# A change to a kernel

A Trainium2 kernel in Tile. Each change is traced through the code before it is run; then its result is given, and at the end why.

## The inputs

From the reference program:

~~~python
D_MODEL = 1024
BATCH = 1
SEQ = 1024
DEPTH = 2
N_MIXERS = 2
A_HEADS = 8
A_HEAD_DIM = 128
A_WIDTH = A_HEADS * A_HEAD_DIM
A_KV_LATENT = 256
IDX_HEADS = 8
IDX_DIM = 64
TOPK_MAX = 256
Q_BLOCK = 128
A_IN_COLS = A_WIDTH + A_KV_LATENT + IDX_HEADS * IDX_DIM + IDX_DIM + IDX_HEADS + A_WIDTH
B_HEADS = 4
B_WIDTH = 2 * D_MODEL
B_V_DIM = B_WIDTH // B_HEADS
B_QK_DIM = B_V_DIM // 2
B_QK_COLS = 2 * B_HEADS * B_QK_DIM
CONV_WIDTH = 4
CHUNK = 64
B_IN_COLS = B_QK_COLS + B_WIDTH + 2 * B_HEADS + B_WIDTH + B_WIDTH
N_A_LAYERS = (DEPTH + 1) // 2
N_B_LAYERS = DEPTH // 2
DEEPNORM_ALPHA = (2 * DEPTH) ** 0.25
DEEPNORM_BETA = (8 * DEPTH) ** -0.25
NORM_EPS = 1e-5
kernel_name = "dsa_mlstm_interleaved_deepnorm"
_drawn_inputs = setup_inputs
def setup_inputs(seed: int = 0) -> dict:
    key = jax.random.key(seed)
    ks = jax.random.split(key, 20)
    f32 = jnp.float32
    def nrm(k, shape, scale):
        return jax.random.normal(k, shape, f32) * scale
    nA, nB = N_A_LAYERS, N_B_LAYERS
    return {
        "x": nrm(ks[0], (BATCH, SEQ, D_MODEL), 1.0),
        "a_w_in": nrm(ks[1], (nA, D_MODEL, A_IN_COLS), D_MODEL ** -0.5),
        "a_kv_norm_g": 1.0 + nrm(ks[2], (nA, A_KV_LATENT), 0.02),
        "a_w_uk": nrm(ks[3], (nA, A_HEADS, A_HEAD_DIM, A_KV_LATENT), A_KV_LATENT ** -0.5),
        "a_w_uv": nrm(ks[4], (nA, A_HEADS, A_KV_LATENT, A_HEAD_DIM), A_KV_LATENT ** -0.5),
        "a_w_out": nrm(ks[5], (nA, A_WIDTH, D_MODEL), A_WIDTH ** -0.5 * DEEPNORM_BETA),
        "a_ln_g": 1.0 + nrm(ks[6], (nA, D_MODEL), 0.02),
        "a_ln_b": nrm(ks[7], (nA, D_MODEL), 0.02),
        "b_w_in": nrm(ks[8], (nB, D_MODEL, B_IN_COLS), D_MODEL ** -0.5),
        "b_i_bias": nrm(ks[9], (nB, B_HEADS), 0.1),
        "b_f_bias": jnp.linspace(3.0, 6.0, B_HEADS, dtype=f32)[None, :] + nrm(ks[10], (nB, B_HEADS), 0.1),
        "b_conv_w": nrm(ks[11], (nB, CONV_WIDTH, B_QK_COLS), CONV_WIDTH ** -0.5),
        "b_conv_b": nrm(ks[12], (nB, B_QK_COLS), 0.02),
        "b_head_norm_g": 1.0 + nrm(ks[13], (nB, B_HEADS, B_V_DIM), 0.02),
        "b_w_out": nrm(ks[14], (nB, B_WIDTH, D_MODEL), B_WIDTH ** -0.5 * DEEPNORM_BETA),
        "b_ln_g": 1.0 + nrm(ks[15], (nB, D_MODEL), 0.02),
        "b_ln_b": nrm(ks[16], (nB, D_MODEL), 0.02),
    }
def setup_inputs(seed=0):
    import zlib
    import numpy as np
    out = dict(_drawn_inputs(seed))
    spreads = {}
    factors = {'a_kv_norm_g': 8.0,
     'a_ln_g': 2.698,
     'b_i_bias': 200.0,
     'b_conv_b': 47.271,
     'b_head_norm_g': 85.546,
     'b_ln_g': 23.449,
     'b_ln_b': 23.425,
     'a_ln_b': 3.792}
    for name, (base, spread) in spreads.items():
        noise = np.random.default_rng([zlib.crc32(name.encode()), seed]).standard_normal(out[name].shape)
        drawn = base * np.exp(spread * noise) if base else spread * noise
        out[name] = __import__('jax').numpy.asarray(drawn.astype(out[name].dtype))
    for name, factor in factors.items():
        out[name] = (out[name] * factor).astype(out[name].dtype)
    return out
~~~

## The kernel

This version passes the check below. Parts that the changes do not touch are left out, as marked.

~~~python
from contextlib import ExitStack
import numpy as np
import concourse.bacc as bacc
import concourse.bass as bass
import concourse.tile as tile
from concourse import mybir
from concourse._compat import with_exitstack
from concourse.masks import make_identity
F32 = mybir.dt.float32
F32R = mybir.dt.float32r
BF16 = mybir.dt.bfloat16
I32 = mybir.dt.int32
AF = mybir.ActivationFunctionType
OP = mybir.AluOpType
T, D = 1024, 1024
NB = 8
# ... lines 17 to 21 left out
B_H, B_QK, B_V = 4, 256, 512
# ... lines 23 to 25 left out
def trunk(ctx, tc, I, out):
    nc = tc.nc
    PE, DVE, ACT, POOL, SP = nc.tensor, nc.vector, nc.scalar, nc.gpsimd, nc.sync
    consts = ctx.enter_context(tc.tile_pool(name="consts", bufs=1))
    dram = ctx.enter_context(tc.tile_pool(name="dram", bufs=1, space=bass.MemoryType.DRAM))
    ps = ctx.enter_context(tc.tile_pool(name="ps", bufs=1, space=bass.MemoryType.PSUM))
    xp = ctx.enter_context(tc.tile_pool(name="xp", bufs=16))
    wctx = ExitStack()
    wp = wctx.enter_context(tc.tile_pool(name="wp", bufs=3))
    def ps_a(name="pa"):
        return ps.tile([128, 512], F32, name=name, tag="a", bufs=4)
    def ps_y(name="py"):
        return ps.tile([128, 2, 512], F32, name=name, tag="y", bufs=2)
    def slab(name, dt=F32, shape=(128, 1024)):
        return xp.tile(list(shape), dt, name=name, tag="x", bufs=16)
    def f32(ap):
        return ap.bitcast(F32)
    def split_sb(src, h, l, eng=None):
        ACT.activation(h, src, AF.Copy)
        (eng or DVE).tensor_tensor(l, src, f32(h), op=OP.subtract)
    def mm3(o, sh, sl, mh, ml, start, stop):
        PE.matmul(o, lhsT=sh, rhs=mh, start=start, stop=False)
        PE.matmul(o, lhsT=sh, rhs=ml, start=False, stop=False)
        PE.matmul(o, lhsT=sl, rhs=mh, start=False, stop=stop)
    def load_w(src, shape, pool_l=False):
        st = wp.tile(list(shape), F32, name="w_st", tag="st", bufs=2)
# ... lines 52 to 57 left out
    ident = consts.tile([128, 128], F32, name="ident")
# ... lines 59 to 72 left out
    actx = ExitStack()
    ap_ = actx.enter_context(tc.tile_pool(name="ap", bufs=1))
# ... lines 75 to 87 left out
    for k in range(8):
        xs = ap_.tile([128, 1024], F32, name="xs", tag="p", bufs=4)
        st = wp.tile([128, 456], F32, name="w_st", tag="st", bufs=2)
        wh = wp.tile([128, 456], F32R, name="w_h", tag="wh", bufs=3)
        wl = wp.tile([128, 456], F32R, name="w_l", tag="wl", bufs=3)
# ... lines 93 to 108 left out
    def proj_T(src, pool_l=False):
        wh, wl = load_w(src, [128, 8, 128], pool_l)
# ... lines 111 to 157 left out
    def scores(b):
        n = 128 * (b + 1)
        nch = 1 if n <= 512 else 2
        w = n // nch
        for ch in range(nch):
            o = slice(ch * w, ch * w + w)
            for h in range(8):
                a = ps_a("sc")
                q = qs[h][:, b * 128:b * 128 + 128]
                PE.matmul(a[:, :w], lhsT=q, rhs=KH[:, o], start=True, stop=False)
                PE.matmul(a[:, :w], lhsT=q, rhs=KL[:, o], start=False, stop=True)
                if h % 2 == 0:
                    r2 = ap_.tile([128, 2, 512], F32, name="r", tag="z", bufs=2)
                r = r2[:, h % 2, :]
                ACT.activation(r[:, :w], a[:, :w], AF.Relu)
                if h == 0:
                    DVE.tensor_scalar(M[b][:, o], r[:, :w], wcol[:, b, h:h + 1], None, op0=OP.mult)
                else:
                    DVE.scalar_tensor_tensor(M[b][:, o], r[:, :w], wcol[:, b, h:h + 1], M[b][:, o],
                                             op0=OP.mult, op1=OP.add)
        POOL.affine_select(M[b][:, n - 128:n], M[b][:, n - 128:n], pattern=[[-1, 128]],
                           compare_op=OP.is_ge, fill=FILL, base=0, channel_multiplier=1)
# ... lines 180 to 220 left out
    def sel_final(g):
# ... lines 222 to 241 left out
        for i, b in enumerate(blocks):
            w = 128 * (b + 1)
            eq, pf = (wide()[:, :w] for _ in range(2))
# ... lines 245 to 253 left out
    def ckv_a():
        w = [load_w(I["w_ckv"][i], [128, 4, 256], True) for i in range(2)]
        for tp in range(4):
            if tp % 2 == 0:
                ckf.append(ap_.tile([128, 4, 256], F32, name="ckf", tag="z", bufs=2))
            a = ps_a("ck")
            for j in range(2):
                t = slice((2 * tp + j) * 128, (2 * tp + j) * 128 + 128)
                for k in range(8):
                    wh, wl = w[k // 4]
# ... lines 264 to 270 left out
    def ckv_b():
# ... lines 272 to 279 left out
        for tp in range(4):
# ... lines 281 to 286 left out
            for ct in range(2):
                src = at[:, ct * 256:ct * 256 + 256]
# ... lines 289 to 313 left out
    def v_piece(p, i):
        uh, ul = uw[p]
        half, sp = divmod(i, 2)
# ... lines 317 to 319 left out
        vh, vl = V[p][half]
# ... lines 321 to 334 left out
    def q_split(h, eng=POOL):
        qh, ql = slab("qh", F32R), slab("ql", F32R)
# ... lines 337 to 344 left out
    def soft(h, g):
        slope = 2.0 ** -(h + 1)
        qh, ql = qsp[h]
        kh, kl = kT[h]
        P = []
        for b in (2 * g, 2 * g + 1):
# ... lines 351 to 368 left out
            DVE.tensor_tensor_reduce(pv, y[:, :nch, :w],
                                     M[b][:].rearrange("p (a b) -> p a b", a=nch), -slope, 3e38,
                                     op0=OP.add, op1=OP.min, accum_out=mx[:])
            ACT.activation(p[:, :n], p[:, :n], AF.Exp, bias=mx[:, 0:1], scale=-1.0,
# ... lines 373 to 375 left out
            P.append(p)
        PR[h, g] = P
    def attend(h, g):
        P = PR.pop((h, g))
        o = ps_a("po")
        vt = V[h // 2]
        hd = slice((h % 2) * 128, (h % 2) * 128 + 128)
        for jp in range(g + 1):
            a = ps_a("pt")
            last = jp == g
            for j in range(2):
                for e in range(2):
                    if last and j == 1 and e == 0:
                        continue
                    s = (2 * jp + j) * 128
                    PE.transpose(a[:, j * 256 + e * 128:j * 256 + e * 128 + 128],
                                 P[e][:, s:s + 128], ident[:])
            th = ap_.tile([128, 512], F32R, name="pth", tag="th", bufs=4)
            tl = ap_.tile([128, 512], F32R, name="ptl", tag="tl", bufs=4)
            s = slice(0, 256 if last else 512)
            ACT.activation(th[:, s], a[:, s], AF.Copy)
            DVE.tensor_tensor(tl[:, s], a[:, s], f32(th[:, s]), op=OP.subtract)
            if last:
                pf = ap_.tile([128, 128], F32, name="pf", tag="pf", bufs=3)
                ACT.activation(pf[:], a[:, 384:512], AF.Copy)
            for j in range(1 if last else 2):
                st = 2 * jp + j
                vh, vl = (v[:, st % 4, hd] for v in vt[st // 4])
                js = slice(j * 256, j * 256 + 256)
                PE.matmul(o[:, :256], lhsT=vh, rhs=th[:, js], start=st == 0, stop=False)
                PE.matmul(o[:, :256], lhsT=vh, rhs=tl[:, js], start=False, stop=False)
                if last:
                    PE.matmul(o[:, 128:256], lhsT=Vf[h // 2][:, g, hd], rhs=pf[:], start=False, stop=False)
                PE.matmul(o[:, :256], lhsT=vl, rhs=th[:, js], start=False, stop=last)
        t = slice(g * 256, g * 256 + 256)
        DVE.tensor_tensor(og[h][:, t], o[:, :256], og[h][:, t], op=OP.mult)
    for i, b in enumerate((7, 4, 3, 6, 2, 5)):
        scores(b)
# ... lines 414 to 425 left out
    for g, (blocks, on_act) in groups.items():
# ... lines 427 to 435 left out
    steps = [(h, g) for h in range(8) for g in range(4)]
    extra = [[] for _ in steps]
    for h in range(1, 8):
        extra[4 * h - 3] += [lambda h=h: q_split(h), lambda h=h: z_load(h), lambda h=h: k_unit(h)]
    for p in range(1, 4):
        extra[8 * p - 5].append(lambda p=p: load_u(p))
        for i in range(4):
            extra[8 * p - 4 + i].append(lambda p=p, i=i: v_piece(p, i))
    soft(*steps[0])
    soft(*steps[1])
    for i, (h, g) in enumerate(steps):
        if i + 2 < len(steps):
            soft(*steps[i + 2])
        attend(h, g)
        for f in extra[i]:
            f()
    actx.close()
    x2ctx = ExitStack()
    x2p = x2ctx.enter_context(tc.tile_pool(name="x2p", bufs=16))
    lctx = ExitStack()
    lp = lctx.enter_context(tc.tile_pool(name="lp", bufs=1))
    lnA = consts.tile([128, 2, 8], F32, name="lnA")
    SP.dma_start(lnA[:], I["a_lnT"])
    W = []
    for k in range(8):
        st = wp.tile([128, 1024], F32, name="w_st", tag="st", bufs=2)
        SP.dma_start(st[:], I["a_w_out"][k])
        h, l = slab("woh", F32R), slab("wol", F32R)
# ... lines 464 to 471 stand in the diff
        for i in range(2):
            DVE.bn_stats(st[:, i, :], r[:, i * 512:i * 512 + 512])
        DVE.bn_aggr(mv[:], st[:].rearrange("p a b -> p (a b)"))
        DVE.tensor_scalar(mv[:, 1:2], mv[:, 1:2], EPS, None, op0=OP.add)
        rs = rsqrt(mv[:, 1:2], 1, pool, pre + "r")
        return mv, rs
    for b in range(NB):
        t = slice(b * 128, b * 128 + 128)
        xr = lp.tile([128, 1024], F32, name="xr", tag="xr", bufs=1)
        SP.dma_start(xr[:], I["x"][t, :])
        oh = wp.tile([128, 8, 128], F32R, name="oh", tag="wh", bufs=3)
        ol = wp.tile([128, 8, 128], F32R, name="ol", tag="wl", bufs=3)
        for h in range(8):
            split_sb(og[h][:, t], oh[:, h, :], ol[:, h, :], POOL)
        y = ps_y("yo")
        for h, hf in ([(h, hf) for h in range(8) for hf in range(2)] if b < 2 else
                      [(h, hf) for hf in range(2) for h in range(8)]):
                n = slice(hf * 512, hf * 512 + 512)
                mm3(y[:, hf, :], oh[:, h, :], ol[:, h, :], W[h][0][:, n], W[h][1][:, n], h == 0, h == 7)
        r = lp.tile([128, 1024], F32, name="r", tag="r", bufs=2)
        DVE.scalar_tensor_tensor(r[:], xr[:], ALPHA, y[:].rearrange("p a b -> p (a b)"),
                                 op0=OP.mult, op1=OP.add)
        mv, rs = ln_stats(r, lp, "la")
        DVE.tensor_scalar(r[:], r[:], mv[:, 0:1], rs[:, 0:1], op0=OP.subtract, op1=OP.mult)
        SP.dma_start(xh_dram[b], r[:])
        for c4 in range(2):
            a = ps_a("xt")
            for c in range(4):
                PE.transpose(a[:, c * 128:c * 128 + 128], r[:, (c4 * 4 + c) * 128:(c4 * 4 + c) * 128 + 128],
                             ident[:])
            for c in range(4):
# ... lines 503 to 512 stand in the diff
    vb = vctx.enter_context(tc.tile_pool(name="vb", bufs=1, side="right"))
    bp = bctx.enter_context(tc.tile_pool(name="bp", bufs=1, side="right"))
    X_dram = dram.tile([B_H, NB, 128, 2312], F32, name="X_dram")
    qk_dram = dram.tile([B_H, 128, 4, 1024], F32, name="qk_dram")
    G_dram = dram.tile([B_H, NB, 128, 4, 128], F32, name="G_dram")
    D_dram = dram.tile([B_H, 128, 1024], F32, name="D_dram")
    row_dram = dram.tile([2, B_H, 1024], F32, name="row_dram")
    r_dram = dram.tile([NB, 128, 1024], F32, name="r_dram")
    dec_dram = dram.tile([B_H, NB], F32, name="dec_dram")
    conv_w = consts.tile([128, 16, 4], F32, name="conv_w")
    SP.dma_start(conv_w[:], I["conv_w"])
    conv_b = consts.tile([128, 16], F32, name="conv_b")
    SP.dma_start(conv_b[:], I["conv_b"])
    hn_g = consts.tile([128, 16], F32, name="hn_g")
    SP.dma_start(hn_g[:], I["hn_g"])
    bias = consts.tile([36, 1], F32, name="bias")
    SP.dma_start(bias[:], I["if_bias"])
    one_zero = consts.tile([128, 4], F32, name="one_zero")
    POOL.memset(one_zero[:, 0:1], 1.0)
    POOL.memset(one_zero[:, 1:4], 0.0)
    acol = consts.tile([128, NB, B_H], F32, name="acol")
    emcol = consts.tile([128, NB, B_H], F32, name="emcol")
    wscol = consts.tile([128, NB, B_H], F32, name="wscol")
    dec = consts.tile([128, B_H, NB], F32, name="dec")
    GC, GV = [], []
    def gates():
        y = [ps_a("yg") for _ in range(2)]
        for c in range(NB):
            PE.transpose(y[c // 4][:36, (c % 4) * 128:(c % 4) * 128 + 128], GC[0][:, c, :], ident[:])
        li = bp.tile([4, 1024], F32, name="li", tag="li")
        small = consts.tile([4, 2 * NB], F32, name="small")
        for i in range(2):
            ACT.activation(li[:, i * 512:i * 512 + 512], y[i][0:4], AF.Identity, bias=bias[0:4, 0:1])
        R = [bp.tile([36, 1024], F32, name=f"f{i}", tag=f"f{i}") for i in range(5)]
        F = [r[32:36, :] for r in R]
        fx, e, u, d, zz = F
        for i in range(2):
            ACT.activation(fx[:, i * 512:i * 512 + 512], y[i][32:36], AF.Identity,
                           bias=bias[32:36, 0:1])
        ACT.activation(e, fx, AF.Abs)
        ACT.activation(e, e, AF.Exp, scale=-1.0)
        DVE.tensor_scalar(u, e, 1.0, None, op0=OP.add)
        DVE.tensor_scalar(d, u, 1.0, None, op0=OP.subtract)
        ACT.activation(u, u, AF.Ln)
        DVE.scalar_tensor_tensor(zz, d, 0.0, e, op0=OP.is_equal, op1=OP.mult)
        DVE.tensor_scalar(d, d, 1e-30, None, op0=OP.max)
        DVE.reciprocal(d, d)
        DVE.tensor_tensor(u, u, e, op=OP.mult)
        DVE.tensor_tensor(u, u, d, op=OP.mult)
        DVE.tensor_tensor(u, u, zz, op=OP.add)
        lf, m, b, A, keep = (r[0:4, :] for r in R)
        DVE.scalar_tensor_tensor(fx, fx, 0.0, u, op0=OP.min, op1=OP.subtract)
# ... lines 565 to 567 left out
        DVE.tensor_tensor_scan(m, lf, li[:], 0.0, op0=OP.add, op1=OP.max)
        DVE.tensor_tensor_scan(b, keep, lf, 0.0, op0=OP.mult, op1=OP.add)
        DVE.tensor_tensor(A, m, b, op=OP.subtract)
        DVE.tensor_tensor(li[:], li[:], b, op=OP.subtract)
# ... lines 572 to 575 left out
        DVE.tensor_tensor(g.rearrange("p (c t) -> p c t", c=NB), A.rearrange("p (c t) -> p c t", c=NB),
                          mprev[:, :, None].to_broadcast([4, NB, 128]), op=OP.subtract)
        ACT.activation(g, g, AF.Exp, scale=-1.0)
        ACT.activation(m, m, AF.Exp, scale=-1.0)
        dr = small[:, NB:2 * NB]
        DVE.tensor_copy(dr, g.rearrange("p (c t) -> p c t", c=NB)[:, :, 127])
        SP.dma_start(row_dram[0], A)
        SP.dma_start(row_dram[1], g)
        SP.dma_start(dec_dram[:], dr)
        GV.extend([li, m])
    def gate_cols():
        li, m = GV
        a = ps_a("gt")
        for i, src in enumerate((li, m)):
            for c in range(NB):
                PE.transpose(a[:, (i * 8 + c) * 4:(i * 8 + c) * 4 + 4], src[:, c * 128:c * 128 + 128],
                             ident[0:4, 0:4])
        DVE.tensor_copy(acol[:], a[:, 0:32].rearrange("p (c h) -> p c h", c=NB))
        DVE.tensor_copy(emcol[:], a[:, 32:64].rearrange("p (c h) -> p c h", c=NB))
    def gate_tables():
# ... lines 596 to 602 stand in the diff
            POOL.affine_select(Av, Av, pattern=[[0, NB], [1, 128]], compare_op=OP.is_ge, fill=BIG, base=0,
                               channel_multiplier=-1)
            for c in range(NB):
                ACT.activation(Av[:, c, :], Av[:, c, :], AF.Exp, scale=-1.0, bias=acol[:, c, h:h + 1])
# ... lines 607 to 629 stand in the diff
            POOL.memset(G[:, :, 4:32], 0.0)
        h, j0 = divmod(c0, 512)
# ... lines 632 to 647 stand in the diff
            DVE.tensor_tensor(vl[:, :, :, 0:256], yv, f32(vh[:, :, :, 0:256]), op=OP.subtract)
            for j in range(2):
                ACT.activation(vh[:, j, :, 256:258], oz, AF.Copy)
                ACT.activation(vl[:, j, :, 256:258], oz, AF.Copy, scale=0.0)
            for o, v in ((VO, vh), (VO + 516, vl)):
                o += 258 * j0
                SP.dma_start(X_dram[h][2 * tp:2 * tp + 2, :, o:o + 258 * nj].rearrange("b p n -> p b n"),
                             f32(v[:].rearrange("p b j n -> p b (j n)")))
            if nv < n:
                for i in range(2):
# ... lines 658 to 719 stand in the diff
            h, l = ((x[:] if e is None else x[:, e]) for x in g)
            for k in range(4):
                c = slice(k * 128, k * 128 + 128)
                mm3(o, h[:, c], l[:, c], *TT[right, k], k == 0, k == 3)
            return o
        def plus(self, u, p):
# ... lines 726 to 731 stand in the diff
            ACT.activation(self.u1[:], p, AF.Copy)
        def s2(self):
            self.out(0, 0, self.u1[:], self.product(ps_a("p2")[:], "A12", "B21"))
        def s6(self):
            self.u2 = self.plus(self.u1, self.product(ps_a("p6")[:], "S2", "T2"))
        def s5(self):
            self.y = ps_y("ys")
            self.product(self.y[:, 0], "S1", "T1")
        def s7(self):
            self.u3 = self.plus(self.u2, self.product(ps_a("p7")[:], "S3", "T3"))
            self.out(1, 1, self.u3[:], self.y[:, 0])
        def s4(self):
            self.out(1, 0, self.u3[:], self.product(ps_a("p4")[:], "A22", "T4"))
        def s3(self):
            u = self.u2[:]
            DVE.tensor_tensor(u, u, self.product(self.y[:, 1], "S4", "B22"), op=OP.add)
            self.out(0, 1, u, self.y[:, 0])
            self.post()
    def row_tile(name):
        return sp.tile([128, 1024], F32, name=name, tag="y", bufs=5)
    SG = {}
    def o_pair(h, i, n):
        t = SG[h, i] = []
        def out(r, c, a, p):
            if not t:
                t.extend([row_tile("sg"), row_tile("sg")])
            d = t[r][:, c * 512:c * 512 + 512]
            DVE.tensor_tensor(d, a, p, op=OP.add)
            ACT.activation(d, d, AF.Sigmoid)
        return Pair(I["w_o"], 4 * h + 2 * i, n, out, lambda: None)
    def z_pair(h, i, n):
        def out(r, c, a, p):
            t = SG[h, i]
            vt = 2 * i + r
            d = t[r][:, c * 512:c * 512 + 512]
            z = sa.tile([128, 512], F32, name="z", tag="z", bufs=1)
            DVE.tensor_tensor(z[:], a, p, op=OP.add)
            ACT.activation(z[:], z[:], AF.Silu)
            DVE.scalar_tensor_tensor(d, z[:], hn_g[:, 4 * h + vt:4 * h + vt + 1], d,
                                     op0=OP.mult, op1=OP.mult)
        def post():
            for r, t in enumerate(SG.pop((h, i))):
                SP.dma_start(G_dram[h][:, :, 2 * i + r, :].rearrange("c p t -> p c t"),
                             t[:].rearrange("p (c t) -> p c t", c=NB))
        return Pair(I["w_z1"], 4 * h + 2 * i, n, out, post)
    def qk_pair(h, i, n):
        t = []
        def out(r, c, a, p):
            if not t:
                t.extend([row_tile("yq"), row_tile("yq")])
            DVE.tensor_tensor(t[r][:, c * 512:c * 512 + 512], a, p, op=OP.add)
        def post():
            for r, y in enumerate(t):
                w = 4 * h + 2 * i + r
                acc = row_tile("acc")
                ACT.activation(acc[:], y[:], AF.Identity, scale=conv_w[:, w, 3:4], bias=conv_b[:, w:w + 1])
                for j in range(1, 4):
                    DVE.scalar_tensor_tensor(acc[:, j:], y[:, 0:1024 - j], conv_w[:, w, 3 - j:4 - j],
                                             acc[:, j:], op0=OP.mult, op1=OP.add)
# ... lines 791 to 903 stand in the diff
        DVE.tensor_scalar(t_[:], t_[:], ALPHA, None, op0=OP.mult)
# ... lines 905 to 911 stand in the diff
        num = ps_y("num")
        for j in range(2):
            mm3(num[:, j, :258], x[0], x[1], vh[:, j, :], vl[:, j, :], True, c == 0)
        if c:
            Cf, Ch, Cl = ST[h]
            for j in range(2):
                for i in range(2):
                    mm3(num[:, j, :258], x[2 + i], x[4 + i], Ch[:, i, j, :], Cl[:, i, j, :], False, i == 1)
        ACT.activation(hr[:, e, :, :], num[:, :, :258], AF.Copy)
        ACT.activation(num[:, :, :256], num[:, :, :256], AF.Square, accum_out=ss[:, e:e + 1])
    def m_update(h, c):
        x, vh, vl, G = IN[h, c]
        if c == NB - 1:
            return
        if c == 0:
            ST[h] = (mp.tile([128, 2, 2, 258], F32, name="Cf", tag="Cf", bufs=2),
                     mp.tile([128, 2, 2, 258], F32R, name="Ch", tag="Ch", bufs=2),
                     mp.tile([128, 2, 2, 258], F32R, name="Cl", tag="Cl", bufs=2))
        Cf, Ch, Cl = ST[h]
        dc = dec[:, h, c:c + 1]
        for i in range(2):
            u = ps_y("up")
            for j in range(2):
                mm3(u[:, j, :258], x[6 + i], x[8 + i], vh[:, j, :], vl[:, j, :], True, True)
            if c == 0:
                ACT.activation(Cf[:, i], u[:, :, :258], AF.Copy)
            else:
                DVE.scalar_tensor_tensor(Cf[:, i], Cf[:, i], dc, u[:, :, :258], op0=OP.mult, op1=OP.add)
            split_sb(Cf[:, i], Ch[:, i], Cl[:, i])
    def m_den(hp, c, hr, ss):
        den = mp.tile([128, 2], F32, name="den", tag="den", bufs=2)
# ... lines 943 to 946 left out
        DVE.tensor_tensor(den[:], den[:], ss[:], op=OP.add)
        DVE.tensor_scalar(den[:], den[:], 1.0 / B_V, None, op0=OP.mult)
        rs = rsqrt(den[:], 2, mp, "mr")
        for e in range(2):
            ACT.activation(hr[:, e, :, 0:256], hr[:, e, :, 0:256], AF.Copy, scale=rs[:, e:e + 1])
    def m_tail(h, c, hr):
        G = IN.pop((h, c))[3]
        e = h % 2
        at = ps_a("hT")
        for vt in range(4):
            PE.transpose(at[:, vt * 128:vt * 128 + 128],
                         hr[:, e, vt // 2, (vt % 2) * 128:(vt % 2) * 128 + 128], ident[:])
        hT = mp.tile([128, 512], F32, name="hT", tag="hT", bufs=1)
        DVE.tensor_tensor(hT[:], at[:], G[:], op=OP.mult)
        oh = mp.tile([128, 512], F32R, name="oh", tag="oh", bufs=2)
        ol = mp.tile([128, 512], F32R, name="ol", tag="ol", bufs=2)
        split_sb(hT[:], oh[:], ol[:])
        return oh, ol
    def out_mm(y, s, hp, O, ks):
        for k in ks:
            oh, ol = O[k // 4]
            c = slice((k % 4) * 128, (k % 4) * 128 + 128)
            w = W2[8 * hp + k]
            mm3(y[:, :s.stop - s.start], oh[:, c], ol[:, c], w[0][:, s], w[1][:, s], k == 0, k == 7)
    def rsqrt_act(x):
        y = mp.tile([128, 1], F32, name="fry", tag="fry", bufs=2)
        u = mp.tile([128, 1], F32, name="fru", tag="fru", bufs=2)
# ... lines 974 to 977 left out
        DVE.scalar_tensor_tensor(y[:], u[:], 1.5, y[:], op0=OP.add, op1=OP.mult)
        return y
    class Out:
        def __init__(self, hp, b, O):
            self.hp, self.b, self.O = hp, b, O
            cuts = (0, 512, 768, 1024) if hp and b == NB - 1 else (0, 512, 1024)
            self.parts = [slice(cuts[i], cuts[i + 1]) for i in range(len(cuts) - 1)]
            self.r = s4("r")
            SP.dma_start(self.r[:], (r_dram if hp else xh_dram)[b])
            if not hp:
                for t_, op in zip(lnt, (OP.mult, OP.add)):
                    DVE.tensor_tensor(self.r[:], self.r[:], t_[:], op=op)
            else:
                self.st = mp.tile([128, 4, 6], F32, name="fst", tag="fst", bufs=2)
            self.y = {}
        def mm(self, i, ks):
            if i not in self.y:
                self.y[i] = ps_a("yo")
            out_mm(self.y[i], self.parts[i], self.hp, self.O, ks)
            if ks[-1] == 7:
                s, r = self.parts[i], self.r
                DVE.tensor_tensor(r[:, s], r[:, s], self.y[i][:, :s.stop - s.start], op=OP.add)
                if self.hp:
                    for j in range(s.start // 256, s.stop // 256):
                        DVE.bn_stats(self.st[:, j, :], r[:, j * 256:j * 256 + 256])
# ... lines 1003 to 1018 left out
    steps = [(hp, c) for hp in range(2) for c in range(NB)]
    prev = None
    K8 = list(range(8))
    for s, (hp, c) in enumerate(steps):
# ... lines 1023 to 1033 left out
        if s + 1 < len(steps):
            hp1, c1 = steps[s + 1]
# ... lines 1036 to 1041 left out
        O = [m_tail(h, c, hr) for h in (A, Bh)]
# ... lines 1043 to 1096 left out
def kernel(**inputs):
    from concourse.bass_utils import run_bass_kernel_spmd
    nc = bacc.Bacc("TRN2", target_bir_lowering=False, num_devices=1)
    arrays, I = {}, {}
    for name, a in pack(inputs).items():
        arrays[f"in_{name}_dram"] = a
        I[name] = nc.dram_tensor(f"in_{name}_dram", a.shape, mybir.dt.from_np(a.dtype),
# ... lines 1104 to 1109 left out
~~~

## The check

Each version is built for the chip and then run in the instruction-level simulator with its race detector on. The run must end, and the outputs must be finite and agree with the reference within bounds. A version can fail by a data race, a semaphore race, a deadlock, NaN or inf, wrong values, a read of memory that it has not written, or a refusal by the build. The simulator fills memory that was never written with NaN and refuses most reads of bytes that still belong to an earlier tile. Tile gives a tile its slot at its first write; tiles of one tag take their slots in the order in which the code first writes them, while other ready work may be reordered; a deadlock over slots is found when the kernel is built.

## Change 1, to the kernel above

~~~diff
--- before.py
+++ after.py
@@ -464,8 +464,9 @@
         for n in (slice(0, 512), slice(512, 1024)):
             split_sb(st[:, n], h[:, n], l[:, n], POOL)
         W.append((h, l))
-    x1h = [x2p.tile([128, 1024], F32R, name="x1h", tag="x2", bufs=16) for _ in range(8)]
-    x1l = [x2p.tile([128, 1024], F32R, name="x1l", tag="x2", bufs=16) for _ in range(8)]
+    def x2half(name, dt=F32R):
+        return x2p.tile([128, 512], dt, name=name, tag="x2", bufs=32)
+    x1 = [[(x2half("x1h"), x2half("x1l")) for _ in range(2)] for _ in range(8)]
     def ln_stats(r, pool, pre):
         st = pool.tile([128, 2, 6], F32, name=pre + "st", tag=pre + "st", bufs=2)
         mv = pool.tile([128, 2], F32, name=pre + "mv", tag=pre + "mv", bufs=2)
@@ -503,10 +504,11 @@
                 k = c4 * 4 + c
                 s = a[:, c * 128:c * 128 + 128]
                 f = lp.tile([128, 128], F32, name="xf", tag="xf", bufs=2)
-                ACT.activation(x1h[k][:, t], s, AF.Identity, scale=lnA[:, 0, k:k + 1],
+                xh1, xl1 = (v[:, (b % 4) * 128:(b % 4) * 128 + 128] for v in x1[k][b // 4])
+                ACT.activation(xh1, s, AF.Identity, scale=lnA[:, 0, k:k + 1],
                                bias=lnA[:, 1, k:k + 1])
                 DVE.tensor_scalar(f[:], s, lnA[:, 0, k:k + 1], lnA[:, 1, k:k + 1], op0=OP.mult, op1=OP.add)
-                DVE.tensor_tensor(x1l[k][:, t], f[:], f32(x1h[k][:, t]), op=OP.subtract)
+                DVE.tensor_tensor(xl1, f[:], f32(xh1), op=OP.subtract)
     lctx.close()
     qctx.close()
     vctx, bctx = ExitStack(), ExitStack()
@@ -596,7 +598,7 @@
         SP.dma_start(dec[:].rearrange("p h c -> p (h c)"),
                      dec_dram[:].rearrange("h c -> (h c)").partition_broadcast(128))
         for h in range(B_H):
-            Ab = row_tile("Ab")
+            Ab = ci_tile("Ab", F32)
             SP.dma_start(Ab[:], row_dram[0, h].partition_broadcast(128))
             Av = Ab[:].rearrange("p (c t) -> p c t", c=NB)
             DVE.tensor_tensor(wscol[:, :, h], acol[:, :, h], Av[:, :, 127], op=OP.subtract)
@@ -607,23 +609,23 @@
             SP.dma_start(D_dram[h], Ab[:])
         ACT.activation(wscol[:], wscol[:], AF.Exp)
     VO = 1280
-    def v_unit(c0, c1, early, mid=None):
+    def v_unit(c0, c1, on_slabs):
         n = c1 - c0
         nv = min(c1, 2048) - c0
         w = []
-        for i in range(4):
-            st = wp.tile([128, 2, n], F32, name="v_st", tag="st", bufs=2)
-            SP.dma_start(st[:], I["w_vg"][:, 2 * i:2 * i + 2, c0:c1])
-            if i < 3:
-                wh = wp.tile([128, 2, n], F32R, name="v_h", tag="wh", bufs=3)
-                wl = wp.tile([128, 2, n], F32R, name="v_l", tag="wl", bufs=3)
-            elif early:
-                wh = vb.tile([128, 2, n], F32R, name="v_h", tag="h2")
-                wl = vb.tile([128, 2, n], F32R, name="v_l", tag="l2")
+        g = 1024 // n // 2 * 2 or 2
+        for i in range(8 // g):
+            st = wp.tile([128, g, n], F32, name="v_st", tag="st", bufs=2)
+            SP.dma_start(st[:], I["w_vg"][:, g * i:g * i + g, c0:c1])
+            if i < 3 and not on_slabs:
+                wh = wp.tile([128, g, n], F32R, name="v_h", tag="wh", bufs=3)
+                wl = wp.tile([128, g, n], F32R, name="v_l", tag="wl", bufs=3)
             else:
-                wh, wl = (slab("v_x", F32R, (128, 2, n)) for _ in range(2))
+                wh, wl = (slab("v_x", F32R, (128, g, n)) for _ in range(2))
+                if on_slabs:
+                    XT.extend([wh, wl])
             split_sb(st[:], wh[:], wl[:])
-            w += [(wh[:, j, :], wl[:, j, :]) for j in range(2)]
+            w += [(wh[:, j, :], wl[:, j, :]) for j in range(g)]
         if nv < n:
             G = bp.tile([128, NB, 36], F32, name="G", tag="G")
             GC.append(G)
@@ -632,16 +634,14 @@
         j0 //= 256
         nj = nv // 256
         for tp in range(4):
-            if mid and tp == 2:
-                mid()
             y = ps_y("yv")
             for j in range(2):
-                t = slice((2 * tp + j) * 128, (2 * tp + j) * 128 + 128)
+                t0 = ((2 * tp + j) % 4) * 128
                 for k in range(8):
-                    mm3(y[:, j, :n], x1h[k][:, t], x1l[k][:, t], *w[k], k == 0, k == 7)
-            pool, bufs = (vb, 1) if early else (ep, 1)
-            vh = pool.tile([128, 2, nj, 258], F32R, name="vh", tag="vh", bufs=bufs)
-            vl = pool.tile([128, 2, nj, 258], F32R, name="vl", tag="vl", bufs=bufs)
+                    xh1, xl1 = (v[:, t0:t0 + 128] for v in x1[k][tp // 2])
+                    mm3(y[:, j, :n], xh1, xl1, *w[k], k == 0, k == 7)
+            vh = vb.tile([128, 2, nj, 258], F32R, name="vh", tag="vh", bufs=1)
+            vl = vb.tile([128, 2, nj, 258], F32R, name="vl", tag="vl", bufs=1)
             yv = y[:, :, :nv].rearrange("p b (j n) -> p b j n", j=nj)
             oz = one_zero[:, 0:4].rearrange("p (j n) -> p j n", j=2)[:, j0:j0 + nj]
             ACT.activation(vh[:, :, :, 0:256], yv, AF.Copy)
@@ -658,62 +658,58 @@
                     DVE.tensor_copy(G[:, 2 * tp:2 * tp + 2, 32 * i:32 * i + 4],
                                     y[:, :, 256 + 4 * i:260 + 4 * i])
     TT = {}
-    def right_factors():
-        for j in range(4):
-            b1 = bp.tile([128, 1024], F32, name="b1", tag="f0")
-            b2 = bp.tile([128, 1024], F32, name="b2", tag="f1")
-            for b_, k in ((b1, j), (b2, 4 + j)):
-                DVE.tensor_tensor(b_[:], f32(x1h[k][:]), f32(x1l[k][:]), op=OP.add)
-            t1, t2 = slice(0, 512), slice(512, 1024)
-            f = bp.tile([128, 2, 512], F32, name="tf", tag="tf")
-            DVE.tensor_tensor(f[:, 0], b1[:, t2], b1[:, t1], op=OP.subtract)
-            DVE.tensor_tensor(f[:, 1], b2[:, t2], f[:, 0], op=OP.subtract)
-            T1 = slab("T1", F32R, (128, 2, 512)), slab("T1", F32R, (128, 2, 512))
-            split_sb(f[:], T1[0][:], T1[1][:])
-            DVE.tensor_tensor(b1[:, t2], b2[:, t2], b1[:, t2], op=OP.subtract)
-            DVE.tensor_tensor(b1[:, t1], b2[:, t1], f[:, 1], op=OP.subtract)
-            T2 = slab("T2", F32R, (128, 2, 512)), slab("T2", F32R, (128, 2, 512))
-            split_sb(b1[:].rearrange("p (a b) -> p a b", a=2), T2[0][:], T2[1][:])
-            TT["T1", j] = (T1[0][:, 0], T1[1][:, 0])
-            TT["T2", j] = (T1[0][:, 1], T1[1][:, 1])
-            TT["T3", j] = (T2[0][:, 1], T2[1][:, 1])
-            TT["T4", j] = (T2[0][:, 0], T2[1][:, 0])
-            TT["B11", j] = (x1h[j][:, t1], x1l[j][:, t1])
-            TT["B21", j] = (x1h[4 + j][:, t1], x1l[4 + j][:, t1])
-            TT["B22", j] = (x1h[4 + j][:, t2], x1l[4 + j][:, t2])
+    XT = []
+    def right_factors(j):
+        b1 = bp.tile([128, 2, 512], F32, name="b1", tag="b1")
+        b2 = bp.tile([128, 2, 512], F32, name="b2", tag="b2")
+        for b_, k in ((b1, j), (b2, 4 + j)):
+            for i in range(2):
+                h, l = x1[k][i]
+                DVE.tensor_tensor(b_[:, i], f32(h[:]), f32(l[:]), op=OP.add)
+        f = bp.tile([128, 2, 512], F32, name="tf", tag="tf")
+        DVE.tensor_tensor(f[:, 0], b1[:, 1], b1[:, 0], op=OP.subtract)
+        DVE.tensor_tensor(f[:, 1], b2[:, 1], f[:, 0], op=OP.subtract)
+        T1, T2 = XT[4 * j:4 * j + 2], XT[4 * j + 2:4 * j + 4]
+        split_sb(f[:], T1[0][:], T1[1][:])
+        DVE.tensor_tensor(b1[:, 1], b2[:, 1], b1[:, 1], op=OP.subtract)
+        DVE.tensor_tensor(b1[:, 0], b2[:, 0], f[:, 1], op=OP.subtract)
+        split_sb(b1[:], T2[0][:], T2[1][:])
+        TT["T1", j] = (T1[0][:, 0], T1[1][:, 0])
+        TT["T2", j] = (T1[0][:, 1], T1[1][:, 1])
+        TT["T3", j] = (T2[0][:, 1], T2[1][:, 1])
+        TT["T4", j] = (T2[0][:, 0], T2[1][:, 0])
+        for n, (k, i) in {"B11": (j, 0), "B21": (4 + j, 0), "B22": (4 + j, 1)}.items():
+            TT[n, j] = tuple(v[:] for v in x1[k][i])
     class Pair:
         def __init__(self, src, i, n, out, post):
             self.src, self.i, self.n, self.out, self.post = src, i, n, out, post
         def prep0(self):
             S = [128, 2, 512]
-            if self.n % 2:
-                s1, s2 = (sa.tile(S, F32, name="p_st", tag="st2", bufs=2) for _ in range(2))
-            else:
-                s1, s2 = (wp.tile(S, F32, name="p_st", tag="st", bufs=2) for _ in range(2))
+            s1, s2 = (wp.tile(S, F32, name="p_st", tag="st", bufs=2) for _ in range(2))
             for s, i in ((s1, self.i), (s2, self.i + 1)):
                 SP.dma_start(s[:].rearrange("p a b -> p (a b)"), self.src[i].rearrange("p k c -> p (k c)"))
             self.s, self.L = (s1, s2), {}
-            self.group(s1, "A11", "A12")
+            self.group(s1[:], "A11", "A12")
         def group(self, src, a, b):
             S = [128, 2, 512]
             g = (wp.tile(S, F32R, name="p_h", tag="wh", bufs=3),
                  wp.tile(S, F32R, name="p_l", tag="wl", bufs=3))
-            split_sb(src[:], g[0][:], g[1][:])
+            split_sb(src, g[0][:], g[1][:])
             self.L[a], self.L[b] = (g, 0), (g, 1)
         def prep1(self):
             s1, s2 = self.s
-            f = sa.tile([128, 2, 512], F32, name="p_f", tag="pf")
+            f = self.f = sa.tile([128, 3, 512], F32, name="p_f", tag="pf")
             DVE.tensor_tensor(f[:, 1], s2[:, 0], s2[:, 1], op=OP.add)
             DVE.tensor_tensor(f[:, 0], f[:, 1], s1[:, 0], op=OP.subtract)
-            self.group(f, "S2", "S1")
+            self.group(f[:, 0:2], "S2", "S1")
             DVE.tensor_tensor(s2[:, 0], s1[:, 0], s2[:, 0], op=OP.subtract)
-            DVE.tensor_tensor(s1[:, 1], s1[:, 1], f[:, 0], op=OP.subtract)
+            DVE.tensor_tensor(f[:, 2], s1[:, 1], f[:, 0], op=OP.subtract)
         def prep2(self):
-            self.group(self.s[1], "S3", "A22")
+            self.group(self.s[1][:], "S3", "A22")
         def prep3(self):
             g3 = (sa.tile([128, 512], F32R, name="p_h3", tag="h3"),
                   sa.tile([128, 512], F32R, name="p_l3", tag="l3"))
-            split_sb(self.s[0][:, 1], g3[0][:], g3[1][:])
+            split_sb(self.f[:, 2], g3[0][:], g3[1][:])
             self.L["S4"] = (g3, None)
         def product(self, o, left, right):
             g, e = self.L[left]
@@ -726,6 +722,18 @@
             t = sa.tile([128, 512], F32, name="u", tag="u", bufs=3)
             DVE.tensor_tensor(t[:], u[:], p, op=OP.add)
             return t
+        def last(self):
+            p6 = self.product(ps_a("p6")[:], "S2", "T2")
+            self.s5()
+            p7 = self.product(ps_a("p7")[:], "S3", "T3")
+            p4 = self.product(ps_a("p4")[:], "A22", "T4")
+            self.s1()
+            self.u2 = self.plus(self.u1, p6)
+            self.u3 = self.plus(self.u2, p7)
+            self.out(1, 1, self.u3[:], self.y[:, 0])
+            self.out(1, 0, self.u3[:], p4)
+            self.s2()
+            self.s3()
         def s1(self):
             p = self.product(ps_a("p1")[:], "A11", "B11")
             self.u1 = sa.tile([128, 512], F32, name="u", tag="u", bufs=3)
@@ -791,113 +799,139 @@
                 ACT.activation(acc[:], acc[:], AF.Silu)
                 SP.dma_start(qk_dram[h][:, 2 * i + r, :], acc[:])
         return Pair(I["w_qk"], 4 * h + 2 * i, n, out, post)
-    def chunk_inputs(h):
-        qk = [slab("qk") for _ in range(4)]
-        for i in (2, 3, 0, 1):
-            SP.dma_start(qk[i][:], qk_dram[h][:, i, :])
-        Dt, gb = slab("Dt"), slab("gb")
-        SP.dma_start(Dt[:], D_dram[h])
-        SP.dma_start(gb[:], row_dram[1, h].partition_broadcast(128))
-        def put(o, n, c0, nc_, t):
-            SP.dma_start(X_dram[h][c0:c0 + nc_, :, o:o + n].rearrange("c p t -> p c t"),
+    class ChunkInputs:
+        def __init__(self, h, g):
+            self.h, self.g = h, g
+        def load(self):
+            h, o = self.h, slice(self.g * 512, self.g * 512 + 512)
+            self.qk = [x2half("ci", F32) for _ in range(4)]
+            self.Dt, self.gb = x2half("Dt", F32), x2half("gb", F32)
+            for i in (2, 3, 0, 1):
+                SP.dma_start(self.qk[i][:], qk_dram[h][:, i, o])
+            SP.dma_start(self.Dt[:], D_dram[h][:, o])
+            SP.dma_start(self.gb[:], row_dram[1, h, o].partition_broadcast(128))
+        def put(self, o, n, c0, nc_, t):
+            SP.dma_start(X_dram[self.h][c0:c0 + nc_, :, o:o + n].rearrange("c p t -> p c t"),
                          f32(t).rearrange("p (c t) -> p c t", c=nc_))
-        for g in range(2):
+        def scores(self):
+            qk, c0 = self.qk, 4 * self.g
             a = ps_a("ms")
             for c in range(4):
-                t = slice((4 * g + c) * 128, (4 * g + c) * 128 + 128)
                 s = slice(c * 128, c * 128 + 128)
-                PE.matmul(a[:, s], lhsT=qk[2][:, t], rhs=qk[0][:, t], start=True, stop=False)
-                PE.matmul(a[:, s], lhsT=qk[3][:, t], rhs=qk[1][:, t], start=False, stop=True)
-            p = slab("p", F32, (128, 512))
-            DVE.scalar_tensor_tensor(p[:], a[:], 1.0 / 16, Dt[:, g * 512:g * 512 + 512],
-                                     op0=OP.mult, op1=OP.mult)
-            pp = slab("pp", F32R, (128, 1024))
-            split_sb(p[:], pp[:, 0:512], pp[:, 512:1024])
-            put(0, 128, 4 * g, 4, pp[:, 0:512])
-            put(128, 128, 4 * g, 4, pp[:, 512:1024])
-        for g in range(4):
+                PE.matmul(a[:, s], lhsT=qk[2][:, s], rhs=qk[0][:, s], start=True, stop=False)
+                PE.matmul(a[:, s], lhsT=qk[3][:, s], rhs=qk[1][:, s], start=False, stop=True)
+            p = self.Dt
+            DVE.scalar_tensor_tensor(p[:], a[:], 1.0 / 16, p[:], op0=OP.mult, op1=OP.mult)
+            ph, pl = x2half("cph"), x2half("cpl")
+            split_sb(p[:], ph[:], pl[:])
+            self.put(0, 128, c0, 4, ph[:])
+            self.put(128, 128, c0, 4, pl[:])
+            for i in range(2):
+                DVE.scalar_tensor_tensor(qk[i][:], qk[i][:], 1.0 / 16, self.gb[:], op0=OP.mult, op1=OP.mult)
+                q = ci_tile("qhl", F32R)
+                split_sb(qk[i][:], q[:, 0:512], q[:, 512:1024])
+                self.put(256 + 128 * i, 128, c0, 4, q[:, 0:512])
+                self.put(512 + 128 * i, 128, c0, 4, q[:, 512:1024])
+        def keys(self, g):
             kt = ps_a("kt")
+            c0 = 4 * self.g + 2 * g
             for c in range(2):
                 t = slice((2 * g + c) * 128, (2 * g + c) * 128 + 128)
                 for i in range(2):
-                    PE.transpose(kt[:, c * 256 + i * 128:c * 256 + i * 128 + 128], qk[2 + i][:, t], ident[:])
-            kk = slab("kk", F32R, (128, 1024))
+                    PE.transpose(kt[:, c * 256 + i * 128:c * 256 + i * 128 + 128], self.qk[2 + i][:, t],
+                                 ident[:])
+            kk = ci_tile("kk", F32R)
             for c in range(2):
-                w = wscol[:, 2 * g + c, h:h + 1]
+                w = wscol[:, c0 + c, self.h:self.h + 1]
                 s, hs, ls = (slice(o + c * 256, o + c * 256 + 256) for o in (0, 0, 512))
                 ACT.activation(kk[:, hs], kt[:, s], AF.Copy, scale=w)
                 DVE.scalar_tensor_tensor(kk[:, ls], kt[:, s], w, f32(kk[:, hs]), op0=OP.mult, op1=OP.subtract)
-            put(768, 256, 2 * g, 2, kk[:, 0:512])
-            put(1024, 256, 2 * g, 2, kk[:, 512:1024])
-        for i in range(2):
-            DVE.scalar_tensor_tensor(qk[i][:], qk[i][:], 1.0 / 16, gb[:], op0=OP.mult, op1=OP.mult)
-            qh, ql = slab("qh", F32R), slab("ql", F32R)
-            split_sb(qk[i][:], qh[:], ql[:])
-            put(256 + 128 * i, 128, 0, 8, qh[:])
-            put(512 + 128 * i, 128, 0, 8, ql[:])
+            self.put(768, 256, c0, 2, kk[:, 0:512])
+            self.put(1024, 256, c0, 2, kk[:, 512:1024])
     def load_w2(k, st, h, l):
         SP.dma_start(st[:], I["b_w_out"][k])
         split_sb(st[:], h[:], l[:])
         return h, l
     W2 = {}
+    v_unit(1792, 2056, False)
+    gates()
+    gate_cols()
+    v_unit(0, 512, True)
+    right_factors(0)
+    right_factors(1)
+    v_unit(512, 1024, False)
+    v_unit(1024, 1536, True)
+    right_factors(2)
+    right_factors(3)
+    v_unit(1536, 1792, False)
+    bctx.close()
+    actx, sctx = ExitStack(), ExitStack()
+    sa = actx.enter_context(tc.tile_pool(name="sa", bufs=1))
+    vctx.close()
+    sp = sctx.enter_context(tc.tile_pool(name="sp", bufs=1, side="right"))
+    def ci_tile(name, dt):
+        return sp.tile([128, 1024], dt, name=name, tag="ci", bufs=2)
     order = ctx.enter_context(ExitStack())
     order.enter_context(tc.manual_schedule(engines={PE.engine}))
-    v_unit(1792, 2056, True)
-    gates()
-    right_factors()
-    v_unit(0, 512, True)
-    actx, sctx = ExitStack(), ExitStack()
-    def mid():
-        nonlocal sa
-        gate_cols()
-        bctx.close()
-        sa = actx.enter_context(tc.tile_pool(name="sa", bufs=1))
-    sa = None
-    v_unit(512, 1024, True, mid)
-    vctx.close()
-    sp = sctx.enter_context(tc.tile_pool(name="sp", bufs=1, side="right"))
     pairs = []
-    for h in range(B_H):
-        for i in range(2):
-            for f in (qk_pair, o_pair, z_pair):
-                pairs.append(f(h, i, len(pairs)))
+    for fs in ((qk_pair,), (o_pair, z_pair)):
+        for h in range(B_H):
+            for i in range(2):
+                for f in fs:
+                    pairs.append(f(h, i, len(pairs)))
+    units = {9 + 3 * u // 2: ChunkInputs(u // 2, u % 2) for u in range(8)}
     p = pairs[0]
     for f in (p.prep0, p.prep1, p.prep2, p.prep3, p.s1, p.s2):
         f()
-    for n, p in enumerate(pairs):
-        q = pairs[n + 1] if n + 1 < len(pairs) else None
-        steps = [p.s6, p.s5, p.s7, p.s4, p.s3]
-        if q:
-            steps = [q.prep0, p.s6, p.s5, q.prep1, p.s7, q.s1, p.s4, q.prep2, q.s2, p.s3, q.prep3]
-        for f in steps:
-            f()
-            if n == 4 and f == p.s7:
-                gate_tables()
+    for n, p in enumerate(pairs[:-1]):
+        q = pairs[n + 1]
+        u = units.get(n)
+        if n + 1 in units:
+            units[n + 1].load()
+        q.prep0()
+        p.s6()
+        p.s5()
+        q.prep1()
+        p.s7()
+        if n == 3:
+            gate_tables()
+        if u:
+            u.scores()
+        if q != pairs[-1]:
+            q.s1()
+        if u:
+            u.keys(0)
+        p.s4()
+        q.prep2()
+        if q != pairs[-1]:
+            q.s2()
+        if u:
+            u.keys(1)
+        p.s3()
+        q.prep3()
+    pairs[-1].last()
+    for k in range(8):
+        W2[k] = load_w2(k, row_tile("w2_st"), slab("wo2", F32R), slab("wo2", F32R))
+    actx.close()
+    x2ctx.close()
+    wctx.close()
+    mp = ctx.enter_context(tc.tile_pool(name="mp", bufs=1))
     sctx.close()
-    actx.close()
     ep = ctx.enter_context(tc.tile_pool(name="ep", bufs=1, side="right"))
-    chunk_inputs(0)
-    v_unit(1024, 1536, False)
-    chunk_inputs(1)
-    v_unit(1536, 1792, False)
-    chunk_inputs(2)
-    chunk_inputs(3)
-    for k in range(8):
-        W2[k] = load_w2(k, wp.tile([128, 1024], F32, name="w2_st", tag="st", bufs=2),
-                        slab("wo2", F32R), slab("wo2", F32R))
     ST, IN = {}, {}
     def m_load(h, c):
-        X = ep.tile([128, VO + 1032], F32R, name="X", tag="X", bufs=3)
-        SP.dma_start(f32(X[:]), X_dram[h, c])
+        X = mp.tile([128, VO + 1032], F32R, name="X", tag="X", bufs=3)
+        if c:
+            SP.dma_start(f32(X[:]), X_dram[h, c])
+        else:
+            for o in (slice(768, VO + 1032), slice(0, 256)):
+                SP.dma_start(f32(X[:, o]), X_dram[h, c][:, o])
         G = ep.tile([128, 512], F32, name="sG", tag="sG", bufs=4)
         SP.dma_start(G[:], G_dram[h, c].rearrange("p v t -> p (v t)"))
         v = X[:, VO:].rearrange("p (a j n) -> p a j n", a=2, j=2)
         IN[h, c] = ([X[:, i * 128:i * 128 + 128] for i in range(10)], v[:, 0], v[:, 1], G)
     for h in range(2):
         m_load(h, 0)
-    x2ctx.close()
-    wctx.close()
-    mp = ctx.enter_context(tc.tile_pool(name="mp", bufs=1))
     lnt = [mp.tile([128, 1024], F32, name=n, tag=n) for n in ("ga", "ba")]
     for t_, n in zip(lnt, ("a_ln_g", "a_ln_b")):
         SP.dma_start(t_[:], I[n].partition_broadcast(128))
@@ -905,7 +939,7 @@
     def s4(name):
         return mp.tile([128, 1024], F32, name=name, tag="s4", bufs=3)
     def w2m():
-        return mp.tile([128, 1024], F32R, name="wo2", tag="w2", bufs=8)
+        return ep.tile([128, 1024], F32R, name="wo2", tag="w2", bufs=8)
     def m_num(h, c, hr, ss):
         x, vh, vl, G = IN[h, c]
         e = h % 2
~~~

### Trace

1. Hunks in order.
 - x1: `x1h/x1l` (16 × 4 KiB, tag "x2") become 32 halves of 2 KiB, same tag.
 - Layer-norm writes go through `x1[k][b // 4]`.
 - `gate_tables`: `Ab` moves to tag "ci" in `sp`.
 - `v_unit`: group size g, `on_slabs`, `XT`; `vh`/`vl` always from `vb`.
 - `right_factors(j)`: tags b1, b2, tf; writes T1/T2 into XT slabs.
 - `Pair`: staging only on "st"; `p_f` gains a third row; new `last`.
 - `ChunkInputs` replaces `chunk_inputs`, using "x2" halves and "ci".
 - Driver: v units first, pools reopened, pair order changed, W2 loads, X moved to `mp`, w2 to `ep`, partial load at c = 0.

2. x1 indexing. Block b writes half b//4, columns (b%4)*128: b=0 gives half 0 at 0; b=5 gives half 1 at 128; b=7 gives half 1 at 384. `v_unit` reads token block 2tp+j from half tp//2 at `((2 * tp + j) % 4) * 128`. tp=2, j=1 is block 5, half 1, column 128. Writers cover every byte read.

3. `v_unit` shapes. n=264: 1024//264=3, g=2, four trips. n=512: g=2. n=256: g=4, two trips, so `wh` uses two of three buffers. Each list w has 8 entries. A [128,4,256] fp32 staging tile is 4 KiB. For c0=1792, j0=1, nj=1, n=264 fits one bank.

4. Do the 16 "x" slabs suffice? W's 16 are released after the layer-norm loop. First writes are then: 2 (unit 1792), 8 XT, 2 (unit 512), 8 XT. At the last two XT tiles, 8+6 XT tiles are live plus the two of unit 512; those two end with that unit's matmuls, which need nothing later. The peak is 16, and slots come from whichever tile has been released.

5. XT use. `right_factors(1)` takes XT[4:8] when XT has 8 entries; j=3 takes XT[12:16] when it has 16. All are [128,2,512] F32R. Rewriting waits for the matmuls that read them as weights, through tracked dependencies. T1 = B12−B11, T2 = B22−T1, T3 = B22−B12, T4 = B21−T2: `b1[:, 0] = b2[:, 0] - f[:, 1]`. The values match the old lines.

6. Which "x2" slots does ChunkInputs get? `TT` keeps B11, B21, B22, so x1[0..3][1] (8 halves) end with unit 1536. Eight slots serve six load tiles plus ph and pl. Units are keyed 9,10,12,13,15,16,18,19. At n=9, `units[10].load()` precedes unit 9's `scores`, so tag order is six tiles, six tiles, ph, pl. Could this deadlock?

7. Unit 10's first two tiles take the two free slots. The next four need unit 9's releases: qk[0], qk[1] and gb end after the gb multiplies and splits into "ci", needing neither ph nor pl; qk[2], qk[3] end after `keys(1)`. That is five releases for four tiles. ph takes the fifth. pl finds 8 live: Dt of 9, six of unit 10, ph. It is served when unit 10's qk[0] is split, which depends on unit 10's own loads and matmuls only. PE order in n=10 never awaits pl of 9; only the DMA put does. ph/pl of unit 10 come after pl of 9 in tag order. No cycle appears.

8. "ci" has two slots: q0, q1, kk, kk in turn, each freed by its puts. Could SP's queue tie a put behind a blocked load? The puts of q0 and q1 become ready before the load waiting on `keys(1)`, so a schedule by readiness issues them first; even if kt of `keys(0)` lingers, four "a" slots cover kt, p4, p2, kt.

9. ChunkInputs data. Columns o of qk, D and gb are the half's own; four chunks c0=4g. ph to 0, pl to 128, qh to 256+128i, ql to 512+128i, kh to 768, kl to 1024, matching `x[2+i]`, `x[4+i]`, `x[6+i]`, `x[8+i]`. `keys(1)` writes chunks 4g+2, 4g+3. wscol comes from n=3 and qk_dram ends at n=7; the first load is at n=8. DRAM tiles are dependency-tracked.

10. Pair pipeline. S4 now lives in `f[:, 2]`; "pf" has one buffer, freed after prep3, before the next prep1. Both pairs share two "st" buffers: s1's reads end in prep1, s2's in prep2, ahead of the next prep0. "wh" holds A11, S2 and S3 groups, three buffers, including in `last`.

11. `last`: p6, p7, p4, p1 hold the four "a" slots; p1 is freed by the copy into u1, so p2 follows. u1, u2, u3 fill tag "u". s3 uses y bank 1 with S4 and adds into u2; bank 0 still holds S1·T1. Before the loop ends, s1 and s2 are skipped for that pair, so neither runs twice. SG exists because the o pair precedes its z pair.

12. Tag "y" with adjacent qk pairs: two yq, the next pair's first yq at s2, then acc, acc: five. The next yq waits on DVE/ACT/DMA work already able to proceed.

13. Unwritten reads? At c=0, X columns 256:768 are not loaded; `m_num` reads x[2..5] only under `if c:`, and m_update reads 768 upward. Closed by that condition.

14. Pools. Right side closes bp then vb, then opens sp; left closes sa, x2p, wp in stack order, then mp. Unit phase: bp = li 4096 + f0–f4 20480 + G 1152 + b1, b2, tf 12288 = 38016; vb 8256; sum 46272. Before: 29824 + 16448 = 46272, the same.

15. Pair phase in bytes: xp 65536, wp 32768, x2 65536, sa 18432 (u 6144, z 2048, pf 6144, h3 and l3 4096), sp 28672: 210944. Against about 212,800 this leaves about 1,900. The visible consts are ident 512, lnA 64, conv_w 256, conv_b 64, hn_g 64, bias 4, one_zero 16, four gate tables 512, small 64: 1556. By the visible consts it fits by about 330 before padding; other lines are hidden. The passing unit phase used 210112 plus the same consts, so growth is 832 B. Late phase: X into mp and w2 into ep swap sides, and ep loses vh/vl, so it shrinks.

16. Manual PE ordering now begins after the v units; those groups each fill separate banks and their dependencies are tracked, so free scheduling keeps the accumulations intact.

17. No certain fault emerges. The riskiest new access is the reuse of eight "x2" halves across overlapping units, closed by the gb multiplies and splits releasing qk[0], qk[1] without ph or pl. The remaining exposure is the narrow pair-phase space. A pass is forecast.

Verdict before the run: it passes the check (chance of passing: 75 in 100).

### Result

The version passed the check. It also gave the right result on a Trainium2 chip.

## Why change 1 passed

A near version deadlocked:

~~~text
DeadlockException: Deadlock detected!
Tile v_x_7486 (needed by I-7488, InstActivation from kernel.py::44) is waiting for a slot of tag 'x' of pool 'xp' (bufs=16); all of that tag's slots are held by T1_6904, T1_6905, T1_7183, T1_7184, T1_7462, T1_7463, T2_6910, T2_6911, T2_7189, T2_7190, T2_7468, T2_7469, v_x_7474, v_x_7475, v_x_7480, v_x_7481.
Tile v_st_7751 (needed by I-7752, InstDMACopy from kernel.py::619) is waiting for a slot of tag 'st' of pool 'wp' (bufs=2); all of that tag's slots are held by v_st_7484, v_st_7490.
[cut]
~~~

From that version to this one:

~~~diff
--- before.py
+++ after.py
@@ -623,4 +623,6 @@
             else:
                 wh, wl = (slab("v_x", F32R, (128, g, n)) for _ in range(2))
+                if on_slabs:
+                    XT.extend([wh, wl])
             split_sb(st[:], wh[:], wl[:])
             w += [(wh[:, j, :], wl[:, j, :]) for j in range(g)]
@@ -657,4 +659,5 @@
                                     y[:, :, 256 + 4 * i:260 + 4 * i])
     TT = {}
+    XT = []
     def right_factors(j):
         b1 = bp.tile([128, 2, 512], F32, name="b1", tag="b1")
@@ -667,9 +670,8 @@
         DVE.tensor_tensor(f[:, 0], b1[:, 1], b1[:, 0], op=OP.subtract)
         DVE.tensor_tensor(f[:, 1], b2[:, 1], f[:, 0], op=OP.subtract)
-        T1 = slab("T1", F32R, (128, 2, 512)), slab("T1", F32R, (128, 2, 512))
+        T1, T2 = XT[4 * j:4 * j + 2], XT[4 * j + 2:4 * j + 4]
         split_sb(f[:], T1[0][:], T1[1][:])
         DVE.tensor_tensor(b1[:, 1], b2[:, 1], b1[:, 1], op=OP.subtract)
         DVE.tensor_tensor(b1[:, 0], b2[:, 0], f[:, 1], op=OP.subtract)
-        T2 = slab("T2", F32R, (128, 2, 512)), slab("T2", F32R, (128, 2, 512))
         split_sb(b1[:], T2[0][:], T2[1][:])
         TT["T1", j] = (T1[0][:, 0], T1[1][:, 0])
@@ -855,10 +857,10 @@
     gates()
     gate_cols()
+    v_unit(0, 512, True)
     right_factors(0)
-    v_unit(0, 512, True)
     right_factors(1)
     v_unit(512, 1024, False)
+    v_unit(1024, 1536, True)
     right_factors(2)
-    v_unit(1024, 1536, True)
     right_factors(3)
     v_unit(1536, 1792, False)
~~~

The tightest place is tag "x", with 16 slots. Each `on_slabs` unit of 512 columns takes four trips of two slabs, 8 in all. The four factor sets need 16 slabs that stay live until the pair products read them through `TT`.

`XT.extend([wh, wl])` and `T1, T2 = XT[4 * j:4 * j + 2], XT[4 * j + 2:4 * j + 4]` make these the same tiles. The factors overwrite weights whose unit has been coded, so no second allocation is needed. At the last two XT tiles, 14 XT slabs and the two of `v_unit(512, 1024, False)` fill 16; those two end with that unit's own matmuls. `v_unit(1536, 1792, False)` takes two trips, both in `wp`.

The near version gave T1 and T2 fresh slabs. Its message lists 12 of them plus four `v_x`, 16 held, with `v_x_7486` waiting: a third trip, likely of `v_unit(1024, 1536, True)`. That unit needs 12 + 8 = 20, and the T slabs are last read by pair products coded later. The wait on `v_st_7751` is likely a consequence.

The kernel before the change also allocated separate T slabs, but its early units put the fourth group in `vb` tags "h2" and "l2". The deciding rule, that a slot frees only after its tile's last access, shows in the message.

The trace in hindsight. The forecast was right. Step 4 decided it: 2, 8, 2, 8 first writes and a peak of 16, with step 5's tracked reuse of XT; the recount agrees. Step 17 ranked "x2" as riskiest, but the near run broke at "x".

Step 7 is false in "depends on unit 10's own loads and matmuls only": the splits of unit 10 also need two "ci" slots, which earlier `kk` tiles hold until their puts.

The sums recount: 46272, 210944 and 1556. The pass settles the open space doubt of step 15, which rested partly on hidden constants, and step 8's guess about put order, as far as the build is concerned.

To carry over. When a change keeps derived tiles live in a tag that later units also use, add those tiles to the next unit's simultaneous need and compare with `bufs`; if the derived values overwrite the unit's own tiles, check that the unit is coded first.
